# A change to a kernel

A Trainium2 kernel in Tile. Each change is traced through the code before it is run; then its result is given, and at the end why.

## The inputs

From the reference program:

~~~python
D_MODEL = 1024
BATCH = 1
SEQ = 1024
DEPTH = 2
N_MIXERS = 2
N_RWKV_LAYERS = (DEPTH + N_MIXERS - 1) // N_MIXERS
N_DIFF_LAYERS = DEPTH // N_MIXERS
NORM_EPS = 1e-6
RW_HEAD = 64
RW_HEADS = D_MODEL // RW_HEAD
RW_WIDTH = RW_HEADS * RW_HEAD
RW_N_PROJ = 4
RW_N_MIX = 6
DECAY_LORA = max(32, int(round(1.8 * D_MODEL ** 0.5 / 32)) * 32)
ICLR_LORA = max(32, int(round(1.8 * D_MODEL ** 0.5 / 32)) * 32)
GN_EPS = 64e-5
DA_HEADS = 8
DA_QK_DIM = D_MODEL // DA_HEADS // 2
DA_V_DIM = 2 * DA_QK_DIM
DA_WIDTH = DA_HEADS * DA_V_DIM
DA_SUBLN_EPS = 1e-5
ROPE_THETA = 10000.0
Q_BLOCK = 128
PLE_DIM = 256
kernel_name = 'rwkv7_diffattn_interleaved_trunk'
_drawn_inputs = setup_inputs
def setup_inputs(seed: int = 0) -> dict:
    key = jax.random.key(seed)
    ks = iter(jax.random.split(key, 40))
    nrm = lambda shape, s: jax.random.normal(next(ks), shape, jnp.float32) * s
    NA, NB, D, C = N_RWKV_LAYERS, N_DIFF_LAYERS, D_MODEL, RW_WIDTH
    lin = jnp.linspace(0.0, 1.0, C, dtype=jnp.float32)
    return {
        'x': nrm((BATCH, SEQ, D), 1.0),
        'p': nrm((DEPTH, BATCH, SEQ, PLE_DIM), 1.0),
        'rw_norm': 1.0 + nrm((NA, D), 0.05),
        'rw_mu': jax.random.uniform(next(ks), (NA, RW_N_MIX, D), jnp.float32),
        'rw_w_in': nrm((NA, D, RW_N_PROJ * C), D ** -0.5),
        'rw_w0': (-7.0 + 5.0 * lin ** 0.85 + 0.5)[None, :] + nrm((NA, C), 0.1),
        'rw_w1': nrm((NA, D, DECAY_LORA), D ** -0.5),
        'rw_w2': nrm((NA, DECAY_LORA, C), 0.1 * DECAY_LORA ** -0.5),
        'rw_a0': nrm((NA, C), 0.1),
        'rw_a1': nrm((NA, D, ICLR_LORA), D ** -0.5),
        'rw_a2': nrm((NA, ICLR_LORA, C), 0.3 * ICLR_LORA ** -0.5),
        'rw_k_k': 0.85 + nrm((NA, C), 0.05),
        'rw_k_a': 1.0 + nrm((NA, C), 0.05),
        'rw_r_k': nrm((NA, RW_HEADS, RW_HEAD), 0.1),
        'rw_ln_w': 1.0 + nrm((NA, C), 0.05),
        'rw_ln_b': nrm((NA, C), 0.02),
        'rw_w_out': nrm((NA, C, D), C ** -0.5),
        'da_norm': 1.0 + nrm((NB, D), 0.05),
        'da_w_in': nrm((NB, D, 4 * DA_HEADS * DA_QK_DIM + 2 * DA_WIDTH), D ** -0.5),
        'da_lq1': nrm((NB, DA_QK_DIM), 0.1),
        'da_lk1': nrm((NB, DA_QK_DIM), 0.1),
        'da_lq2': nrm((NB, DA_QK_DIM), 0.1),
        'da_lk2': nrm((NB, DA_QK_DIM), 0.1),
        'da_subln': 1.0 + nrm((NB, DA_V_DIM), 0.05),
        'da_w_out': nrm((NB, DA_WIDTH, D), DA_WIDTH ** -0.5),
        'pe_norm': 1.0 + nrm((DEPTH, D), 0.05),
        'pe_w_gate': nrm((DEPTH, D, D), D ** -0.5),
        'pe_w_proj': nrm((DEPTH, PLE_DIM, D), PLE_DIM ** -0.5),
        'final_norm': 1.0 + nrm((D,), 0.05),
    }
def setup_inputs(seed=0):
    import zlib
    import numpy as np
    out = dict(_drawn_inputs(seed))
    spreads = {}
    factors = {'rw_w1': 8.0,
     'rw_w2': 8.0,
     'rw_a0': 3.151,
     'rw_k_k': 3.187,
     'rw_ln_w': 2.747,
     'rw_ln_b': 5.623,
     'da_lq1': 8.0,
     'da_lk1': 8.0,
     'da_lq2': 6.653,
     'da_lk2': 8.0,
     'da_subln': 3.692,
     'pe_norm': 4.604}
    for name, (base, spread) in spreads.items():
        noise = np.random.default_rng([zlib.crc32(name.encode()), seed]).standard_normal(out[name].shape)
        drawn = base * np.exp(spread * noise) if base else spread * noise
        out[name] = __import__('jax').numpy.asarray(drawn.astype(out[name].dtype))
    for name, factor in factors.items():
        out[name] = (out[name] * factor).astype(out[name].dtype)
    return out
~~~

## The kernel

This version passes the check below. Parts that the changes do not touch are left out, as marked.

~~~python
import math
from contextlib import ExitStack
import numpy as np
import concourse.bass as bass
import concourse.tile as tile
from concourse import bass_utils, mybir
from concourse.masks import make_identity
from concourse._compat import with_exitstack
F32 = mybir.dt.float32
F32R = mybir.dt.float32r
BF16 = mybir.dt.bfloat16
I32 = mybir.dt.int32
# ... lines 13 to 15 left out
PSUM = bass.MemoryType.PSUM
DRAM = bass.MemoryType.DRAM
P = 128
D = 1024
SEQ = 1024
KT = D // P
NT = SEQ // P
L = 64
NCH = SEQ // L
# ... lines 25 to 30 left out
def trunk(ctx: ExitStack, tc: tile.TileContext, A, out, stop=None):
    nc = tc.nc
    V, S, G, T = nc.vector, nc.scalar, nc.gpsimd, nc.tensor
    cp = ctx.enter_context(tc.tile_pool(name="const", bufs=1, reuse_waits="tile"))
    dp = ctx.enter_context(tc.tile_pool(name="scratch", bufs=1, space=DRAM))
    ident = cp.tile([P, P], F32, name="ident")
# ... lines 37 to 40 left out
    pp_d = [dp.tile([SEQ, D], F32, name=f"pp_d{i}") for i in range(2)]
# ... lines 42 to 45 left out
    def rsqrt(y, a, t):
        V.tensor_scalar(out=y.bitcast(I32), in0=a.bitcast(I32), scalar1=1, scalar2=None,
                        op0=ALU.arith_shift_right)
        V.tensor_scalar(out=y.bitcast(I32), in0=y.bitcast(I32), scalar1=-1.0,
                        scalar2=float(0x5F3759DF), op0=ALU.mult, op1=ALU.add)
        for _ in range(3):
            V.tensor_tensor(out=t, in0=y, in1=y, op=ALU.mult)
            V.scalar_tensor_tensor(out=t, in0=t, scalar=-0.5, in1=a, op0=ALU.mult, op1=ALU.mult)
            V.scalar_tensor_tensor(out=y, in0=t, scalar=1.5, in1=y, op0=ALU.add, op1=ALU.mult)
    def mean_eps(ms, ss, n, eps):
        V.tensor_scalar(out=ms, in0=ss, scalar1=1.0 / n, scalar2=eps, op0=ALU.mult, op1=ALU.add)
    def split(hi, lo, src, lo_eng=None):
        S.activation(hi, src, AF.Copy)
        (lo_eng or G).tensor_tensor(out=lo, in0=src, in1=hi.bitcast(F32), op=ALU.subtract)
    def mm3(ps, ah, al, bh, bl, start, stop):
        T.matmul(ps, lhsT=ah, rhs=bh, start=start, stop=False)
        T.matmul(ps, lhsT=ah, rhs=bl, start=False, stop=False)
        T.matmul(ps, lhsT=al, rhs=bh, start=False, stop=stop)
# ... lines 64 to 76 left out
    NB = lambda nm, **k: tc.tile_pool(name=nm, bufs=1, reuse_waits="tile", **k)
    NP = lambda nm: tc.tile_pool(name=nm, bufs=1, space=PSUM, reuse_waits="tile")
    def ple_load(ly, mk):
        ph, wh = [], []
        for kt in range(2):
            for lst, src, nm in ((ph, A["pT"], "p"), (wh, A["pwp"], "wp")):
                r = mk(f"{nm}{ly}{kt}", F32)
                nc.sync.dma_start(out=r, in_=src[ly, :, kt])
                h, lo = mk(f"{nm}h{ly}{kt}", F32R), mk(f"{nm}l{ly}{kt}", F32R)
# ... lines 86 to 88 left out
    def ple_half(pp, ly, i, hf, ops, mk, mb=4):
        ph, wh = ops
        ts_, hs = slice(i * P, (i + 1) * P), slice(hf * 512, hf * 512 + 512)
        ps = pp.tile([P, 512], F32, tag="mm", name=f"pps{ly}{i}{hf}", bufs=mb)
        for kt in range(2):
# ... lines 94 to 98 left out
        for hf in range(2):
            ple_half(pp, ly, i, hf, ops, mk)
    with NB("ab") as ab, NP("psab") as pp:
        hT = ab.tile([P, KT, SEQ + 1], F32, name="hT")
# ... lines 103 to 109 left out
        G.tensor_scalar(out=ha0, in0=vec["a0"], scalar1=0.5, scalar2=None, op0=ALU.mult)
        hka = ab.tile([P, KT], F32, name="hka")
        G.tensor_scalar(out=hka, in0=vec["k_a"], scalar1=0.5, scalar2=None, op0=ALU.mult)
        hka1 = ab.tile([P, KT], F32, name="hka1")
        G.tensor_scalar(out=hka1, in0=vec["k_a"], scalar1=-0.5, scalar2=1.0, op0=ALU.mult, op1=ALU.add)
        half = lambda hf: slice(hf * 512, hf * 512 + 512)
        def xslot(nm, n=512):
# ... lines 117 to 123 left out
        def make_xm(g, kt, hf):
            h, lo = xslot(f"xm{g}_{kt}_{hf}")
# ... lines 126 to 137 left out
        def wload(nm, src):
            r = wraw(nm + "r")
            nc.sync.dma_start(out=r, in_=src)
            h, lo = wpair(nm)
            split(h, lo, r)
            return h, lo
        def dense_T(g, src, xm, ev, nxt, tick=lambda: None):
            new = [None, None]
            for jp in range(KT // 2):
                w = [wload(f"w{g}_{2 * jp + q}", src[2 * jp + q].rearrange("p k c -> p (k c)")) for q in range(2)]
                for hf in range(2):
                    for q in range(2):
                        ps = pp.tile([P, 512], F32, tag="mm", name=f"d{g}{2 * jp + q}{hf}", bufs=4)
                        for kt in range(KT):
                            cs = slice(kt * P, (kt + 1) * P)
# ... lines 153 to 159 left out
        with NB("pl") as pl:
# ... lines 161 to 168 left out
            def xnorm(ts, xs):
# ... lines 170 to 174 left out
                cs = slice(ts[0], ts[-1] + 1)
# ... lines 176 to 180 left out
                        ps = pp.tile([P, 4, P], F32, tag="tr", name=f"xtr{i}_{hf}", bufs=2)
# ... lines 182 to 186 left out
            def hsplit(hf):
                for kt in range(KT):
                    h, lo = xslot(f"hs{kt}{hf}", 513)
# ... lines 190 to 208 left out
            for nm, cf in (("c", cA), ("p", cB)):
# ... lines 210 to 214 left out
                h, lo = wpair("lws" + nm)
# ... lines 216 to 218 left out
        with NB("cpool") as cpl:
# ... lines 220 to 224 left out
            with NB("lo") as lw:
# ... lines 226 to 229 left out
                def lora(hf):
                    ps = pp.tile([P, 512], F32, tag="aux", name=f"hid{hf}", bufs=2)
                    for kt in range(KT):
                        cs = slice(kt * P, (kt + 1) * P)
                        h, lo = hs[hf][kt]
# ... lines 235 to 240 left out
                def decay(i):
                    sg = lw.tile([P, D], F32, tag="sg", name=f"dec{i}", bufs=2)
# ... lines 243 to 248 left out
                        ps = pp.tile([P, 4, 2, L], F32, tag="tr", name=f"cs{i}{hf}", bufs=2)
# ... lines 250 to 264 left out
            with NB("kr") as a3:
                def tmp(nm):
                    return a3.tile([P, HC, L], F32, tag="tmp", name=nm, bufs=6)
                def ev_k(j, hf, ps):
# ... lines 269 to 294 left out
                    sq = tmp(f"kks{j}{hf}")
                    S.activation(sq, kk, AF.Square)
                    pt = pp.tile([P, 8, L], F32, tag="tr", name=f"kst{j}{hf}", bufs=2)
# ... lines 298 to 320 left out
        tip_cm = tc.tile_pool(name="tip", bufs=1, reuse_waits="tile", side="right")
        tip = tip_cm.__enter__()
        tis = [tip.tile([P, 32, L], F32, name=f"ti{q}") for q in range(4)]
        with NB("iv") as iv:
            def inv4(tag, nm):
                return iv.tile([P, 32, 32], F32, tag=tag, name=nm, bufs=1)
            def inv_steps():
                for q in range(4):
# ... lines 329 to 382 left out
                    for hf in range(2):
                        hs_ = slice(hf * 16, hf * 16 + 16)
                        for st in range(2):
                            o = 64 * st
                            pg = pp.tile([P, 16, 32], F32, tag="tr", name=f"pg{q}{hf}{st}", bufs=2)
# ... lines 388 to 394 left out
                            po = pp.tile([P, 16, 32], F32, tag="tr", name=f"po{q}{hf}{st}", bufs=2)
# ... lines 396 to 404 left out
            def ev_g(j, hf, ps):
                e = ab.tile([P, 512], F32, tag="xmt", name=f"ge{j}{hf}", bufs=3)
                S.activation(e, ps, AF.Tanh, scale=0.5)
                V.tensor_scalar(out=e, in0=e, scalar1=0.5, scalar2=0.5, op0=ALU.mult, op1=ALU.add)
# ... lines 409 to 411 left out
            for q in range(4):
                wv = [wload(f"wv{q}{k2}", A["wv"][q, k2].rearrange("p k c -> p (k c)")) for k2 in range(2)]
                for i in range(NT):
                    x_ = xm[i // 4]
                    ts_ = slice((i % 4) * P, (i % 4 + 1) * P)
                    ps = pp.tile([P, 512], F32, tag="mm", name=f"v{q}{i}", bufs=4)[:, 0:256]
                    for kt in range(KT):
                        cs = slice((kt % 4) * 256, (kt % 4) * 256 + 256)
                        mm3(ps, x_[kt][0][:, ts_], x_[kt][1][:, ts_], wv[kt // 4][0][:, cs], wv[kt // 4][1][:, cs],
                            kt == 0, kt == KT - 1)
# ... lines 422 to 427 left out
            dense_T(3, A["wT"][2], new, ev_g, None, lambda: tick(3))
            tick(1000)
    def slot(nm):
        t = de.tile([P, 2, D], F32R, tag="r", name=nm, bufs=RB)
        return t[:, 0], t[:, 1]
    def wrow(nm, src, own=None, scale=None, lo_eng=None):
        r = de.tile([P, D], F32, tag="raw", name=nm + "r", bufs=RAW)
        nc.sync.dma_start(out=r, in_=src)
        if own is None:
            h, lo = slot(nm)
        elif isinstance(own, tuple):
            h, lo = own
        else:
            h = own.tile([P, D], F32R, name=nm + "h")
            lo = own.tile([P, D], F32R, name=nm + "l")
        if scale is None:
            split(h, lo, r, lo_eng)
        else:
            S.activation(h, r, AF.Copy, scale=scale)
            V.scalar_tensor_tensor(out=lo, in0=r, scalar=scale, in1=h.bitcast(F32), op0=ALU.mult, op1=ALU.subtract)
# ... lines 448 to 456 stand in the diff
        mmask = co.tile([P, 2, P], F32, name="mmask")
        nc.sync.dma_start(out=mmask, in_=A["mmask"])
        state = []
        for st in range(2):
            s_ = co.tile([P, 4, P], F32, name=f"state{st}")
            G.memset(s_, 0.0)
            state.append(s_)
        rks = co.tile([P, KT, 2], F32, name="rks")
        G.memset(rks, 0.0)
        for h in range(2):
            hs = slice(h * 64, h * 64 + 64)
            G.tensor_copy(out=rks[hs, :, h], in_=vec["r_k"][hs])
        lnw = d.tile([P, D], F32, name="lnw")
        nc.sync.dma_start(out=lnw, in_=A["lnw"].to_broadcast([P, D]))
        kview = lambda t: t.rearrange("p (k t) -> p k t", t=P)
        dt_ = lambda tag, nm, bufs=1, dt=F32: d.tile([P, D], dt, tag=tag, name=nm, bufs=bufs)
        units = {}
        def stage1(st, c):
            px = st
            j0 = 4 * st
            u = f"{st}_{c}"
            kkr = co.tile([P, 4, P], F32, tag="kkr", name="kkr" + u, bufs=NU)
            kb = co.tile([P, 4, P], F32, tag="kb", name="kb" + u, bufs=2)
            oc = slice((1 - px) * L, (1 - px) * L + L)
# ... lines 481 to 488 left out
            def bonus():
                pr = co.tile([P, 4, L], F32, tag="prod", name="pr" + u, bufs=1)
                G.tensor_tensor(out=pr, in0=kkr[:, :, oc], in1=kb[:, :, oc], op=ALU.mult)
                pt = pp.tile([P, 512], F32, tag="t", name="prt" + u, bufs=2)
                for p_ in range(4):
                    T.matmul(pt[0:L, 2 * p_:2 * p_ + 2], lhsT=pr[:, p_], rhs=rks[:, j0 + p_], start=True, stop=True)
                po = (c % 2) * 64
                S.copy(bon[po:po + 64, c // 2, st * 8:st * 8 + 8], pt[0:L, 0:8])
            def turn():
# ... lines 498 to 500 left out
                pt = pp.tile([P, 4, P], F32, tag="t", name="kbt" + u, bufs=2)
# ... lines 502 to 512 left out
        def chain_x(st, c):
# ... lines 514 to 520 left out
            px_ = pp.tile([P, 4, 2, L], F32, tag="xy", name="xy" + u, bufs=2)
# ... lines 522 to 530 left out
            if c < NCH - 1:
                spl = co.tile([P, 4, L], F32, tag="spl", name="spl" + u, bufs=2)
                for h in range(2):
                    hs = slice(h * 64, h * 64 + 64)
                    G.tensor_tensor(out=spl[hs], in0=state[st][hs, :, hs],
                                    in1=plast[hs, j0:j0 + 4, c:c + 1].to_broadcast([64, 4, L]), op=ALU.mult)
            x = co.tile([P, 4, 2, L], F32, tag="x", name="x" + u, bufs=2)
            S.copy(x[xs_], px_[xs_])
            ctx_c[st] = (xs_, ys_, vu, px_, spl, x)
        def chain_u(st, c):
            xs_, ys_, vu, px_, spl, x = ctx_c[st]
            ti = tis[c // 4]
            pu = pp.tile([P, 4, 2, L], F32, tag="us", name=f"u{st}_{c}", bufs=2)
            for p_ in range(4):
                for h in range(2):
                    T.matmul(pu[xs_, p_, h], lhsT=ti[xs_, (c % 4) * 8 + h * 4 + p_], rhs=x[xs_, p_, h],
                             start=True, stop=True)
            V.tensor_tensor(out=vu[xs_], in0=pu[xs_],
                            in1=rn[xs_, c].rearrange("p h j -> p j h").unsqueeze(3).to_broadcast([64, 4, 2, L]),
                            op=ALU.mult)
        def chain_s(st, c):
            xs_, ys_, vu, px_, spl, x = ctx_c[st]
            kkr, kbn, m = units.pop((st, c))
            px = st
            rc = slice((1 - px) * L, (1 - px) * L + L)
            if c < NCH - 1:
                pS = pp.tile([P, 4, L], F32, tag="us", name=f"s{st}_{c}", bufs=2)
                for h in range(2):
                    hs = slice(h * 64, h * 64 + 64)
                    for p_ in range(4):
                        T.matmul(pS[hs, p_], lhsT=kbn[:, p_, hs], rhs=vu[:, p_, h], start=True, stop=True)
                    V.tensor_tensor(out=state[st][hs, :, hs], in0=pS[hs], in1=spl[hs], op=ALU.add)
            for p_ in range(4):
                for h in range(2):
                    T.matmul(px_[ys_, p_, h], lhsT=m[:, h, p_, rc], rhs=vu[:, p_, h],
                             start=False, stop=True, skip_group_check=True)
            po = (c % 2) * 64
            S.copy(D1[c // 2]["y"][po:po + 64, st * 512:st * 512 + 512], px_[ys_].rearrange("p j h l -> p (j h l)"))
        D1 = {}
        wo = []
# ... lines 571 to 578 stand in the diff
            w = D1[i]
            rows = slice(i * P, (i + 1) * P)
            y = w["y"]
            def load():
                w["v"] = dt_("vn", f"vn{i}")
                nc.sync.dma_start(out=w["v"], in_=v_d[rows, :])
                w["sg"] = kview(dt_("sg", f"sg{i}"))
                nc.sync.dma_start(out=w["sg"], in_=sg_d[:, :, rows].rearrange("j p t -> p j t"))
                w["x"] = dt_("xr", f"xr{i}")
                nc.sync.dma_start(out=w["x"], in_=A["x"][rows, :])
            def norm():
                y3 = y.rearrange("p (h l) -> p h l", l=L)
                st = d.tile([P, 4, 16], F32, tag="gst", name=f"gst{i}", bufs=2)
                V.tensor_reduce(out=st[:, 0], in_=y3, axis=AX.X, op=ALU.add)
                V.tensor_scalar(out=st[:, 0], in0=st[:, 0], scalar1=-1.0 / L, scalar2=None, op0=ALU.mult)
                V.tensor_tensor(out=y3, in0=y3, in1=st[:, 0].unsqueeze(2).to_broadcast([P, 16, L]), op=ALU.add)
                sq = dt_("sq", f"ysq{i}")
                S.activation(sq, y, AF.Square)
                w["st"], w["sq"] = st, sq
            def norm2():
                st, sq, vn = w["st"], w["sq"], w["v"]
                y3 = y.rearrange("p (h l) -> p h l", l=L)
                V.tensor_reduce(out=st[:, 1], in_=sq.rearrange("p (h l) -> p h l", l=L), axis=AX.X, op=ALU.add)
                mean_eps(st[:, 1], st[:, 1], L, 64e-5)
                rsqrt(st[:, 2], st[:, 1], st[:, 3])
                V.tensor_tensor(out=y3, in0=y3, in1=st[:, 2].unsqueeze(2).to_broadcast([P, 16, L]), op=ALU.mult)
                G.tensor_tensor(out=y, in0=y, in1=lnw, op=ALU.mult)
                v3 = vn.rearrange("p (h l) -> p h l", l=L)
                G.tensor_tensor(out=v3, in0=v3, in1=bon[:, i].unsqueeze(2).to_broadcast([P, 16, L]), op=ALU.mult)
                V.tensor_tensor(out=y, in0=y, in1=vn, op=ALU.add)
                w["gh"] = kview(dt_("gh", f"gh{i}", 2, F32R))
                w["gl"] = kview(dt_("gl", f"gl{i}", 2, F32R))
                w["ps"] = [None, None]
            def turn(hf):
                yg, gh, gl = w["sg"], w["gh"], w["gl"]
                ps = pp.tile([P, 4, P], F32, tag="t", name=f"ytr{i}{hf}", bufs=2)
                hs = slice(hf * 4, hf * 4 + 4)
# ... lines 616 to 621 left out
            def mms(hf, k0):
                gh, gl = w["gh"], w["gl"]
                cs = slice(hf * 512, hf * 512 + 512)
                if k0 == 0:
                    w["ps"][hf] = pp.tile([P, 512], F32, tag="mm", name=f"op{i}{hf}", bufs=2)
# ... lines 627 to 629 left out
                if k0 + 2 == KT:
                    V.tensor_tensor(out=w["x"][:, cs], in0=w["ps"][hf], in1=w["x"][:, cs], op=ALU.add)
                    if hf == 1:
                        nc.sync.dma_start(out=h1_d[rows, :], in_=w["x"])
                        sq = dt_("sq", f"h1sq{i}")
                        S.activation(sq, w["x"], AF.Square, accum_out=ss1[:, i:i + 1])
            def mk(hf, k0):
                return lambda: mms(hf, k0)
            m0, m1 = [[(mk(hf, k0), 1280) for k0 in range(0, KT, 2)] for hf in range(2)]
# ... lines 639 to 653 left out
        for f, _ in stage1(0, 0) + stage1(1, 0):
            f()
        later = [[] for _ in range(NCH + 6)]
        ptags = [("y", 3)] * 2 + [("sg", 1), ("vn", 1)] + [("gh", 2)] * 2 + [("gl", 2)] * 2
        rawt = [("xr", 1), ("sq", 1)]
        def pmk(nm, dt):
            tag, n = (ptags if dt is F32R else rawt).pop(0)
            if dt is F32:
                rawt.append((tag, n))
            return dt_(tag, nm, n, dt)
        pw1 = ple_load(1, pmk)
        for kt in range(KT):
            wo_row(kt)
        def stp(nm):
            return co.tile([P, 512], F32, tag="pst", name=nm, bufs=2)
        def ple1(i, hf):
            return lambda: ple_half(pp, 1, i, hf, pw1, stp, 2)
        for i in range(NT):
            later[i // 4] += [(ple1(i, hf), 1280) for hf in range(2)]
        for c in range(NCH):
            if c % 2 == 0:
                D1[c // 2] = {"y": dt_("y", f"y{c // 2}", 3)}
            work = weave(stage1(0, c + 1) + stage1(1, c + 1) if c + 1 < NCH else [], later[c])
            tot = sum(x[1] for x in work)
            def fill(budget):
                while work and budget > 0:
                    f, cost = work.pop(0)
                    f()
                    budget -= cost
            chain_x(0, c)
            chain_x(1, c)
            fill(tot * 0.4)
            chain_u(0, c)
            chain_u(1, c)
            fill(tot * 0.3)
            chain_s(0, c)
            chain_s(1, c)
            fill(1e9)
            if c % 2:
                for x, pc in enumerate(d1_pieces(c // 2)):
                    later[c + 1 + x - (x > 0 and c == NCH - 1)].extend(pc)
        co_cm.__exit__(None, None, None)
        tip_cm.__exit__(None, None, None)
# ... lines 697 to 795 stand in the diff
                        T.transpose(ps[:, k2, q], n2s[q][:, kt * P:(kt + 1) * P], ident)
                    pf = ps[:, k2].rearrange("p q t -> p (q t)")
                    g = vec["da_norm"][:, kt:kt + 1]
                    h_, l_ = hT2[kt][0][:, ts_], hT2[kt][1][:, ts_]
# ... lines 800 to 814 stand in the diff
        return
    DH = 8
    with tc.tile_pool(name="at", bufs=1, reuse_waits="tile") as at, tc.tile_pool(name="psat", bufs=1, space=PSUM, reuse_waits="tile") as pp:
        rc = at.tile([P, NT, 32], F32, name="rc")
        nc.sync.dma_start(out=rc, in_=A["rcos"])
        rsn = at.tile([P, NT, 32], F32, name="rsn")
        nc.sync.dma_start(out=rsn, in_=A["rsin"])
        cmf = at.tile([P, 4, L], F32, tag="rp2", name="cmf", bufs=2).rearrange("p a l -> p (a l)")[:, 0:P]
        nc.sync.dma_start(out=cmf, in_=A["causal"])
        cmb = at.tile([P, P], BF16, name="cmb")
        V.tensor_copy(out=cmb, in_=cmf)
        idb = at.tile([P, P], BF16, name="idb")
        V.tensor_copy(out=idb, in_=ident)
        lamt = at.tile([P, 4, L], F32, tag="rp2", name="lamt", bufs=2)
        nc.sync.dma_start(out=lamt.rearrange("p a l -> p (a l)"), in_=A["lam"].to_broadcast([P, 4 * L]))
        lr = at.tile([P, 2], F32, name="lr")
        for q in range(2):
            V.tensor_tensor(out=lamt[:, 2 * q], in0=lamt[:, 2 * q], in1=lamt[:, 2 * q + 1], op=ALU.mult)
            V.tensor_reduce(out=lr[:, q:q + 1], in_=lamt[:, 2 * q], axis=AX.X, op=ALU.add)
        S.activation(lr, lr, AF.Exp)
        nlam = at.tile([P, 1], F32, name="nlam")
        V.tensor_tensor(out=nlam, in0=lr[:, 1:2], in1=lr[:, 0:1], op=ALU.subtract)
# ... lines 837 to 842 stand in the diff
            hh, ll = slot(f"dw{h}{k4}")
            split(hh, ll, r, lo_eng)
            H[h]["w"].append((hh, ll))
        def head(h):
            H[h] = dict(
                w=[], rp={}, sg={}, ob={},
                k1=at.tile([P, 2, SEQ], F32R, tag="k1", name=f"k1_{h}", bufs=2),
                k2=at.tile([P, SEQ], F32R, tag="k2", name=f"k2_{h}", bufs=2),
                vh=at.tile([P, NT, P], F32, tag="vh", name=f"vh{h}", bufs=2),
                st=at.tile([P, 3, NT], F32, tag="ost", name=f"ost{h}", bufs=2))
        def pmm(h, i, part):
            c = H[h]
            w = c["w"]
            ts_ = slice(i * P, (i + 1) * P)
            if part == 0:
                c["ps"] = pp.tile([P, 512], F32, tag="mm", name=f"qkv{h}{i}", bufs=2)
            ps = c["ps"]
            for kt in range(4 * part, 4 * part + 4):
                cs = slice((kt % 2) * 512, (kt % 2) * 512 + 512)
                mm3(ps, hT2[kt][0][:, ts_], hT2[kt][1][:, ts_], w[kt // 2][0][:, cs], w[kt // 2][1][:, cs],
                    kt == 0, kt == KT - 1)
# ... lines 864 to 866 left out
            t1 = at.tile([P, 4, L], F32, tag="rp1", name=f"rp{h}{i}", bufs=3)
            t2 = at.tile([P, 4, L], F32, tag="rp2", name=f"rq{h}{i}", bufs=2)
            half = lambda t: t.rearrange("p a (b l) -> p a b l", b=2)
            co4 = rc[:, i].unsqueeze(1).unsqueeze(1).to_broadcast([P, 4, 2, 32])
            si4 = rsn[:, i].unsqueeze(1).unsqueeze(1).to_broadcast([P, 4, 2, 32])
            V.tensor_tensor(out=half(t1), in0=half(p3), in1=co4, op=ALU.mult)
            V.tensor_tensor(out=half(t2), in0=half(p3), in1=si4, op=ALU.mult)
            S.copy(c["vh"][:, i], ps[:, 256:384])
            sg = at.tile([P, P], F32, tag="sg", name=f"sg{h}{i}", bufs=12)
            S.activation(sg, ps[:, 384:512], AF.Tanh, scale=0.5)
            V.scalar_tensor_tensor(out=sg, in0=sg, scalar=1.0, in1=ps[:, 384:512], op0=ALU.add, op1=ALU.mult)
            G.tensor_tensor(out=t1[:, :, 0:32], in0=t1[:, :, 0:32], in1=t2[:, :, 32:64], op=ALU.subtract)
            G.tensor_tensor(out=t1[:, :, 32:64], in0=t1[:, :, 32:64], in1=t2[:, :, 0:32], op=ALU.add)
            c["rp"][i] = t1
            c["sg"][i] = sg
        def qkt(h, i):
            c = H[h]
            pt = pp.tile([P, 2, 2, P], F32, tag="tr", name=f"qkt{h}{i}", bufs=2)
# ... lines 885 to 890 left out
            k1, k2 = c["k1"], c["k2"]
# ... lines 892 to 898 left out
        def scores(h, i):
            c = H[h]
            k1, k2 = c["k1"], c["k2"]
# ... lines 902 to 904 left out
            l_ = at.tile([P, 2], F32, tag="l", name=f"l{h}{i}", bufs=4)
            for m in range(2):
                me = slice(64 * m, 64 * m + 64)
                ps = pp.tile([P, SEQ], F32, tag="sc", name=f"sc{h}{i}{m}", bufs=2)
                for b0 in range(0, n, 512):
                    b1 = min(max(n, b0 + 256), b0 + 512)
                    T.matmul(ps[:, b0:b1], lhsT=q1[:, m, ts_], rhs=k1[:, m, b0:b1], start=True, stop=False)
                    if b1 >= n:
                        T.matmul(ps[:, ts_], lhsT=idb, rhs=cmb, start=False, stop=False)
                    T.matmul(ps[:, b0:b1], lhsT=q1[me, m, ts_], rhs=k2[me, b0:b1], start=False, stop=True)
                mx = at.tile([P, 1], F32, tag="mx", name=f"mx{h}{i}{m}", bufs=4)
                V.tensor_reduce(out=mx, in_=ps[:, 0:n], axis=AX.X, op=ALU.max)
                V.tensor_scalar(out=mx, in0=mx, scalar1=-0.125, scalar2=None, op0=ALU.mult)
                e = at.tile([P, SEQ], F32, tag="e", name=f"e{h}{i}{m}", bufs=3)
                S.activation(e[:, 0:n], ps[:, 0:n], AF.Exp, scale=0.125, bias=mx, accum_out=l_[:, m:m + 1])
                es.append(e)
            c[i] = (es, l_)
        def combine(h, i):
            c = H[h]
            n = (i + 1) * P
            es, l_ = c[i]
            r = at.tile([P, 2], F32, tag="r2", name=f"r{h}{i}", bufs=4)
            V.reciprocal(r, l_)
            V.scalar_tensor_tensor(out=r[:, 1:2], in0=r[:, 1:2], scalar=l_[:, 0:1], in1=nlam,
                                   op0=ALU.mult, op1=ALU.mult)
            V.scalar_tensor_tensor(out=es[0][:, 0:n], in0=es[1][:, 0:n], scalar=r[:, 1:2], in1=es[0][:, 0:n],
                                   op0=ALU.mult, op1=ALU.add)
            c[i] = (es[0], r)
        def values(h, i):
            c = H[h]
            e, r = c.pop(i)
            aT = []
            for k0 in range(0, i + 1, 4):
                k1 = min(k0 + 4, i + 1)
                pt = pp.tile([P, 4, P], F32, tag="tr", name=f"at{h}{i}{k0}", bufs=2)
                for kb in range(k0, k1):
                    T.transpose(pt[:, kb - k0], e[:, kb * P:(kb + 1) * P], ident)
                a_ = at.tile([P, 4, P], F32, tag="aT", name=f"aT{h}{i}{k0}", bufs=3)
                V.tensor_copy(out=a_[:, 0:k1 - k0], in_=pt[:, 0:k1 - k0])
                aT.append(a_)
# ... lines 945 to 951 stand in the diff
            S.activation(sq, ob, AF.Square, accum_out=c["st"][:, 0, i:i + 1])
        def finish(h, i0):
            c = H[h]
            st = c["st"]
            cs = slice(i0, i0 + 4)
            mean_eps(st[:, 0, cs], st[:, 0, cs], P, 1e-5)
            rsqrt(st[:, 1, cs], st[:, 0, cs], st[:, 2, cs])
            V.tensor_scalar(out=st[:, 1, cs], in0=st[:, 1, cs], scalar1=0.5 * (1.0 - LI), scalar2=None, op0=ALU.mult)
            for i in range(i0, i0 + 4):
# ... lines 961 to 1059 stand in the diff
                pref(i + 1)
            EE[i] = proj_N(pp, f"fg{i}", *EE[i], wg)
            postf(i)
def _consts():
    tri = np.zeros((P, P), np.float32)
    for b in range(2):
        tri[b * L:(b + 1) * L, b * L:(b + 1) * L] = np.triu(np.full((L, L), -math.exp(-0.5), np.float32))
    strict = np.triu(np.ones((L, L), np.float32), 1)
    incl = np.triu(np.ones((L, L), np.float32))
    half = [np.concatenate(p, 1) for p in ((strict, incl), (incl, strict))]
    mm = np.stack([np.concatenate([h, h], 0) for h in half], 1)
    causal = np.where(np.arange(P)[None, :] <= np.arange(P)[:, None], 0.0, NEG).astype(np.float32)
    pos = np.arange(SEQ, dtype=np.float32)
    inv = (1.0 / (np.float32(10000.0) ** (np.arange(0, 64, 2, dtype=np.float32) / np.float32(64)))).astype(np.float32)
    ang = (pos[:, None] * inv[None, :]).astype(np.float32)
    c, s = np.cos(ang).astype(np.float32), np.sin(ang).astype(np.float32)
    tok = lambda a: a.reshape(NT, P, 32).transpose(1, 0, 2)
    return {"tri": tri, "mmask": mm, "causal": causal,
            "rcos": tok(c), "rsin": tok(s)}
def _arrays(inp):
    a = {k: np.asarray(v) for k, v in inp.items()}
    vec = lambda t: t.reshape(KT, P).T
    rows = lambda w: w.reshape(-1, P, w.shape[-1]).transpose(1, 0, 2)
# ... lines 1083 to 1085 left out
    w = a["rw_w_in"][0].reshape(KT, P, 4, KT, P)
    wv = a["rw_w_in"][0].reshape(2, 4, P, 4, 4, 256)[:, :, :, 2]
    dw = a["da_w_in"][0]
    r = {
        "x": a["x"][0],
        "vecs": np.stack([vec(c) for c in cols], 1),
        "pT": a["p"][:, 0].transpose(0, 2, 1).reshape(2, 2, P, SEQ).transpose(0, 2, 1, 3),
        "pwp": a["pe_w_proj"].reshape(2, 2, P, D).transpose(0, 2, 1, 3),
        "wa": rows(np.concatenate([a["rw_w1"][0], a["rw_a1"][0]], 1)),
# ... lines 1095 to 1121 left out
~~~

## The check

Each version is built for the chip and then run in the instruction-level simulator with its race detector on. The run must end, and the outputs must be finite and agree with the reference within bounds. A version can fail by a data race, a semaphore race, a deadlock, NaN or inf, wrong values, a read of memory that it has not written, or a refusal by the build. The simulator fills memory that was never written with NaN and refuses most reads of bytes that still belong to an earlier tile. Tile gives a tile its slot at its first write; tiles of one tag take their slots in the order in which the code first writes them, while other ready work may be reordered; a deadlock over slots is found when the kernel is built.

## Change 1, to the kernel above

~~~diff
--- before.py
+++ after.py
@@ -448,9 +448,63 @@
         return h, lo
     def gate_row(ly, kt, own=None):
         return wrow(f"pwg{ly}{kt}", A["pwg"][ly, :, kt], own, vec[f"pe{ly}"][:, kt:kt + 1])
+    def bcast(pool, nm, src):
+        t = pool.tile([P, D], F32, name=nm)
+        nc.sync.dma_start(out=t, in_=src.to_broadcast([P, D]))
+        return t
+    def stats(pool, nm):
+        return pool.tile([P, 1], F32, tag="st1", name=nm, bufs=8)
+    def rms_rs(pool, nm, ss, n, eps):
+        ms, rs, t = stats(pool, nm + "m"), stats(pool, nm + "r"), stats(pool, nm + "t")
+        mean_eps(ms, ss, n, eps)
+        rsqrt(rs, ms, t)
+        return rs
+    def transpose_split(pp, nm, src, hi, lo, scale=None, tag="tr"):
+        for hf in range(2):
+            ps = pp.tile([P, 4, P], F32, tag=tag, name=f"{nm}{hf}", bufs=2)
+            for q in range(4):
+                T.transpose(ps[:, q], src[:, (hf * 4 + q) * P:(hf * 4 + q + 1) * P], ident)
+            h_, l_ = hi(hf), lo(hf)
+            if scale is None:
+                S.activation(h_, ps, AF.Copy)
+                V.tensor_tensor(out=l_, in0=ps, in1=h_.bitcast(F32), op=ALU.subtract)
+            else:
+                S.activation(h_, ps, AF.Copy, scale=scale)
+                V.scalar_tensor_tensor(out=l_, in0=ps, scalar=scale, in1=h_.bitcast(F32),
+                                       op0=ALU.mult, op1=ALU.subtract)
+    def proj_N(pp, nm, ah, al, w, tag="mm", bufs=4, by_row=False):
+        pss = [pp.tile([P, 512], F32, tag=tag, name=f"{nm}{hf}", bufs=bufs) for hf in range(2)]
+        order = [(hf, kt) for kt in range(KT) for hf in range(2)] if by_row else [
+            (hf, kt) for hf in range(2) for kt in range(KT)]
+        for hf, kt in order:
+            cs = slice(hf * 512, hf * 512 + 512)
+            mm3(pss[hf], ah[:, kt], al[:, kt], w[kt][0][:, cs], w[kt][1][:, cs], kt == 0, kt == KT - 1)
+        return pss
+    def ple_tail(mk, pool, nm, pss, h, pp_src):
+        th = mk("sq", nm + "th")
+        ppt = mk("vn", nm + "pp")
+        nc.sync.dma_start(out=ppt, in_=pp_src)
+        for hf in range(2):
+            cs = slice(hf * 512, hf * 512 + 512)
+            S.activation(th[:, cs], pss[hf], AF.Tanh, scale=0.5)
+            V.scalar_tensor_tensor(out=th[:, cs], in0=th[:, cs], scalar=1.0, in1=ppt[:, cs], op0=ALU.add, op1=ALU.mult)
+            V.scalar_tensor_tensor(out=h[:, cs], in0=th[:, cs], scalar=0.5, in1=h[:, cs], op0=ALU.mult, op1=ALU.add)
+        ss = stats(pool, nm + "ss")
+        S.activation(th, h, AF.Square, accum_out=ss)
+        return ss
+    h2_d = dp.tile([SEQ, D], F32, name="h2_d")
+    o_d = dp.tile([SEQ, D], F32, name="o_d")
+    def tiles(pool, **bufs):
+        def mk(tag, nm, dt=F32):
+            return pool.tile([P, D], dt, tag=tag, name=nm, bufs=bufs[tag])
+        return mk
+    kview = lambda t: t.rearrange("p (k t) -> p k t", t=P)
     NU = 4
     ss1 = cp.tile([P, NT], F32, name="ss1")
     h1_d = dp.tile([SEQ, D], F32, name="h1_d")
+    dw = ctx.enter_context(NB("dw"))
+    def big(kt, x, nm, dt=F32R):
+        return dw.tile([P, D], dt, tag=f"b{kt}{x}", name=nm, bufs=1)
     with NB("d") as d, NP("psco") as pp:
         co_cm = NB("core")
         co = co_cm.__enter__()
@@ -571,8 +625,7 @@
         def wo_row(kt):
             r = dt_("xr" if kt % 2 else "sq", f"rwo{kt}r")
             nc.sync.dma_start(out=r, in_=A["rwo"][:, kt])
-            h = d.tile([P, D], F32R, name=f"rwo{kt}h")
-            lo = d.tile([P, D], F32R, name=f"rwo{kt}l")
+            h, lo = big(kt, 0, f"rwo{kt}h"), big(kt, 1, f"rwo{kt}l")
             split(h, lo, r, V)
             wo.append((h, lo))
         def d1_pieces(i):
@@ -697,99 +750,41 @@
         RB = 7
         RAW = 2
         de = ctx.enter_context(NB("de", side="right"))
+        d2_cm = NB("d2")
+        d2 = d2_cm.__enter__()
         wg = []
-        tail = [p for x in later[NCH:] for p in x]
-        for n, (f, _) in enumerate(tail):
-            f()
-            if n % 2 and len(wg) < RB:
-                wg.append(gate_row(0, len(wg)))
-    if stop == "B":
-        return
-    def bcast(pool, nm, src):
-        t = pool.tile([P, D], F32, name=nm)
-        nc.sync.dma_start(out=t, in_=src.to_broadcast([P, D]))
-        return t
-    def stats(pool, nm):
-        return pool.tile([P, 1], F32, tag="st1", name=nm, bufs=8)
-    def rms_rs(pool, nm, ss, n, eps):
-        ms, rs, t = stats(pool, nm + "m"), stats(pool, nm + "r"), stats(pool, nm + "t")
-        mean_eps(ms, ss, n, eps)
-        rsqrt(rs, ms, t)
-        return rs
-    def transpose_split(pp, nm, src, hi, lo, scale=None):
-        for hf in range(2):
-            ps = pp.tile([P, 4, P], F32, tag="tr", name=f"{nm}{hf}", bufs=2)
-            for q in range(4):
-                T.transpose(ps[:, q], src[:, (hf * 4 + q) * P:(hf * 4 + q + 1) * P], ident)
-            h_, l_ = hi(hf), lo(hf)
-            if scale is None:
-                S.activation(h_, ps, AF.Copy)
-                V.tensor_tensor(out=l_, in0=ps, in1=h_.bitcast(F32), op=ALU.subtract)
-            else:
-                S.activation(h_, ps, AF.Copy, scale=scale)
-                V.scalar_tensor_tensor(out=l_, in0=ps, scalar=scale, in1=h_.bitcast(F32),
-                                       op0=ALU.mult, op1=ALU.subtract)
-    def proj_N(pp, nm, ah, al, w):
-        pss = []
-        for hf in range(2):
-            cs = slice(hf * 512, hf * 512 + 512)
-            ps = pp.tile([P, 512], F32, tag="mm", name=f"{nm}{hf}", bufs=4)
-            for kt in range(KT):
-                mm3(ps, ah[:, kt], al[:, kt], w[kt][0][:, cs], w[kt][1][:, cs], kt == 0, kt == KT - 1)
-            pss.append(ps)
-        return pss
-    def ple_tail(mk, pool, nm, pss, h, pp_src):
-        th = mk("sq", nm + "th")
-        ppt = mk("vn", nm + "pp")
-        nc.sync.dma_start(out=ppt, in_=pp_src)
-        for hf in range(2):
-            cs = slice(hf * 512, hf * 512 + 512)
-            S.activation(th[:, cs], pss[hf], AF.Tanh, scale=0.5)
-            V.scalar_tensor_tensor(out=th[:, cs], in0=th[:, cs], scalar=1.0, in1=ppt[:, cs], op0=ALU.add, op1=ALU.mult)
-            V.scalar_tensor_tensor(out=h[:, cs], in0=th[:, cs], scalar=0.5, in1=h[:, cs], op0=ALU.mult, op1=ALU.add)
-        ss = stats(pool, nm + "ss")
-        S.activation(th, h, AF.Square, accum_out=ss)
-        return ss
-    h2_d = dp.tile([SEQ, D], F32, name="h2_d")
-    o_d = dp.tile([SEQ, D], F32, name="o_d")
-    def tiles(pool, **bufs):
-        def mk(tag, nm, dt=F32):
-            return pool.tile([P, D], dt, tag=tag, name=nm, bufs=bufs[tag])
-        return mk
-    kview = lambda t: t.rearrange("p (k t) -> p k t", t=P)
-    db = ctx.enter_context(NB("db"))
-    hT2 = [[db.tile([P, D], F32R, tag=f"hT{kt}{x}", name=f"hT{kt}{x}", bufs=1) for x in "hl"] for kt in range(KT)]
-    with tc.tile_pool(name="d2", bufs=1, reuse_waits="tile") as d, tc.tile_pool(name="psd", bufs=1, space=PSUM, reuse_waits="tile") as pp:
-        mk = tiles(d, y=2, vn=2, sg=3, h=3, sq=1, gh=2, gl=2)
-        wg.append(gate_row(0, RB, d))
-        D2 = {}
+        def gate_w():
+            kt = len(wg)
+            wg.append(gate_row(0, kt, None if kt < RB else tuple(d2.tile([P, D], F32R, name=f"wg7{x}") for x in "hl")))
+        D2, hT2 = {}, []
         def pre2(i):
-            h1 = mk("h", f"h1b{i}")
+            h1 = d2.tile([P, D], F32, tag="h", name=f"h1b{i}", bufs=3)
             nc.sync.dma_start(out=h1, in_=h1_d[i * P:(i + 1) * P, :])
             rs = rms_rs(d, f"pe{i}", ss1[:, i:i + 1], D, 1e-6)
-            n = mk("y", f"n{i}")
+            n = dt_("y", f"n{i}", 3) if i < 2 else dt_("sg" if i % 2 else "xr", f"n{i}")
             V.tensor_scalar(out=n, in0=h1, scalar1=rs, scalar2=None, op0=ALU.mult)
-            gh = kview(mk("gh", f"ph{i}", F32R))
-            gl = kview(mk("gl", f"pl{i}", F32R))
-            transpose_split(pp, f"ptr{i}", n, lambda hf: gh[:, hf * 4:hf * 4 + 4], lambda hf: gl[:, hf * 4:hf * 4 + 4])
+            gh = kview(dt_("gh", f"ph{i}", 2, F32R))
+            gl = kview(dt_("gl", f"pl{i}", 2, F32R))
+            transpose_split(pp, f"ptr{i}", n, lambda hf: gh[:, hf * 4:hf * 4 + 4], lambda hf: gl[:, hf * 4:hf * 4 + 4],
+                            tag="t")
             D2[i] = (h1, gh, gl)
         def mms2(i):
             h1, gh, gl = D2[i]
-            D2[i] = (h1, proj_N(pp, f"pg{i}", gh, gl, wg))
+            D2[i] = (h1, proj_N(pp, f"pg{i}", gh, gl, wg, ("mm", "xy")[i % 2], 2, i == NT - 1))
         def post2(i):
             h1, pss = D2[i]
             rows = slice(i * P, (i + 1) * P)
-            ss = ple_tail(mk, d, f"ple0{i}", pss, h1, pp_d[0][rows, :])
+            ss = ple_tail(lambda tag, nm: dt_(tag, nm), d, f"ple0{i}", pss, h1, pp_d[0][rows, :])
             nc.sync.dma_start(out=h2_d[rows, :], in_=h1)
             rs = rms_rs(d, f"da{i}", ss, D, 1e-6)
-            n2 = mk("sg", f"n2{i}")
+            n2 = dt_("y", f"n2{i}", 3)
             V.tensor_scalar(out=n2, in0=h1, scalar1=rs, scalar2=None, op0=ALU.mult)
             D2[i] = n2
         def turn2(i):
             ts_ = slice((i - 1) * P, (i + 1) * P)
             n2s = (D2.pop(i - 1), D2.pop(i))
             for kp in range(KT // 2):
-                ps = pp.tile([P, 2, 2, P], F32, tag="tr", name=f"htr{i}{kp}", bufs=2)
+                ps = pp.tile([P, 2, 2, P], F32, tag="us", name=f"htr{i}{kp}", bufs=2)
                 for k2 in range(2):
                     kt = kp * 2 + k2
                     for q in range(2):
@@ -800,15 +795,37 @@
                     S.activation(h_, pf, AF.Copy, scale=g)
                     V.scalar_tensor_tensor(out=l_, in0=pf, scalar=g, in1=h_.bitcast(F32),
                                            op0=ALU.mult, op1=ALU.subtract)
+        def run(pieces):
+            for f, _ in pieces:
+                f()
+        t6 = later[NCH]
+        n6 = 6
+        run(t6[:n6])
+        for _ in range(3):
+            gate_w()
+        run(t6[n6:])
+        for _ in range(3):
+            gate_w()
+        m1, t7 = later[NCH + 1][:4], later[NCH + 1][4:]
+        run(m1)
         pre2(0)
-        for i in range(NT):
+        gate_w()
+        gate_w()
+        mms2(0)
+        run(t7)
+        run(later[NCH + 2])
+        pre2(1)
+        post2(0)
+        hT2 += [(big(kt, 0, f"hT{kt}h"), big(kt, 1, f"hT{kt}l")) for kt in range(KT)]
+        for i in range(1, NT):
             if i + 1 < NT:
                 pre2(i + 1)
             mms2(i)
-            if i % 2 == 0 and i:
+            if i % 2 == 0:
                 turn2(i - 1)
             post2(i)
         turn2(NT - 1)
+        d2_cm.__exit__(None, None, None)
     if stop == "D":
         nc.sync.dma_start(out=out["h1"], in_=h1_d)
         nc.sync.dma_start(out=out["h2"], in_=h2_d)
@@ -837,6 +854,8 @@
         V.tensor_scalar(out=nlam, in0=nlam, scalar1=-LI, scalar2=None, op0=ALU.add)
         H = {}
         q1 = at.tile([P, 2, SEQ], F32R, name="q1")
+        sub = at.tile([P, 1], F32, name="sub")
+        nc.sync.dma_start(out=sub, in_=A["subln"])
         def wload2(h, k4, lo_eng):
             r = de.tile([P, D], F32, tag="raw", name=f"dw{h}{k4}r", bufs=RAW)
             nc.sync.dma_start(out=r, in_=A["dqkvg"][h, k4])
@@ -945,7 +964,7 @@
             po = pp.tile([P, P], F32, tag="mm", name=f"av{h}{i}", bufs=2)
             for kb in range(i + 1):
                 T.matmul(po, lhsT=aT[kb // 4][:, kb % 4], rhs=c["vh"][:, kb], start=(kb == 0), stop=(kb == i))
-            ob = at.tile([P, P], F32, tag="ob", name=f"o{h}{i}", bufs=6)
+            ob = at.tile([P, P], F32, tag="ob", name=f"o{h}{i}", bufs=8)
             S.activation(ob, po, AF.Copy, scale=r[:, 0:1])
             c["ob"][i] = ob
             sq = at.tile([P, P], F32, tag="osq", name=f"os{h}{i}", bufs=1)
@@ -961,99 +980,129 @@
                 ob = c["ob"].pop(i)
                 V.scalar_tensor_tensor(out=ob, in0=ob, scalar=st[:, 1, i:i + 1], in1=c["sg"].pop(i),
                                        op0=ALU.mult, op1=ALU.mult)
-                nc.sync.dma_start(out=o_d[i * P:(i + 1) * P, h * P:(h + 1) * P], in_=ob)
+                if h == DH - 1:
+                    c.setdefault("o7", {})[i] = ob
+                else:
+                    nc.sync.dma_start(out=o_d[i * P:(i + 1) * P, h * P:(h + 1) * P], in_=ob)
+        wo, EE, h3 = [], {}, [None] * NT
+        def wo_row(kt):
+            wo.append(wrow(f"dwo{kt}", A["dwo"][:, kt],
+                           None if kt < RB else (big(0, 0, "dwo7h"), big(0, 1, "dwo7l")), lo_eng=V if kt in (4, 6) else G))
+        def eturn(i):
+            og = big(1, i % 2, f"og{i}", F32)
+            nc.sync.dma_start(out=og[:, 0:7 * P], in_=o_d[i * P:(i + 1) * P, 0:7 * P])
+            h3[i] = big(4 + i // 2, i % 2, f"h3{i}", F32)
+            nc.sync.dma_start(out=h3[i], in_=h2_d[i * P:(i + 1) * P, :])
+            gh, gl = kview(big(2 + i % 2, 0, f"oh{i}")), kview(big(2 + i % 2, 1, f"ol{i}"))
+            for k0, k1 in ((0, 4), (4, 7)):
+                ps = pp.tile([P, 4, P], F32, tag="tr", name=f"otr{i}{k0}", bufs=2)
+                for kt in range(k0, k1):
+                    T.transpose(ps[:, kt - k0], og[:, kt * P:(kt + 1) * P], ident)
+                pv = ps[:, 0:k1 - k0]
+                S.activation(gh[:, k0:k1], pv, AF.Copy, scale=sub)
+                V.scalar_tensor_tensor(out=gl[:, k0:k1], in0=pv, scalar=sub, in1=gh[:, k0:k1].bitcast(F32),
+                                       op0=ALU.mult, op1=ALU.subtract)
+            EE[i] = (gh, gl)
+        def emm(i, hf):
+            gh, gl = EE[i]
+            cs = slice(hf * 512, hf * 512 + 512)
+            ps = pp.tile([P, 512], F32, tag="mm", name=f"do{i}{hf}", bufs=2)
+            for kt in range(7):
+                mm3(ps, gh[:, kt], gl[:, kt], wo[kt][0][:, cs], wo[kt][1][:, cs], kt == 0, kt == 6)
+            V.tensor_tensor(out=h3[i][:, cs], in0=ps, in1=h3[i][:, cs], op=ALU.add)
+        def emm7(i, ob):
+            pt = pp.tile([P, P], F32, tag="tr", name=f"o7{i}", bufs=2)
+            T.transpose(pt, ob, ident)
+            g7 = at.tile([P, 2, P], F32R, tag="rp1", name=f"g7{i}", bufs=3)
+            S.activation(g7[:, 0], pt, AF.Copy, scale=sub)
+            V.scalar_tensor_tensor(out=g7[:, 1], in0=pt, scalar=sub, in1=g7[:, 0].bitcast(F32),
+                                   op0=ALU.mult, op1=ALU.subtract)
+            for hf in range(2):
+                cs = slice(hf * 512, hf * 512 + 512)
+                ps = pp.tile([P, 512], F32, tag="mm", name=f"do7{i}{hf}", bufs=2)
+                mm3(ps, g7[:, 0], g7[:, 1], wo[7][0][:, cs], wo[7][1][:, cs], True, True)
+                V.tensor_tensor(out=h3[i][:, cs], in0=ps, in1=h3[i][:, cs], op=ALU.add)
+            sq = at.tile([P, SEQ], F32, tag="e", name=f"h3sq{i}", bufs=3)
+            S.activation(sq, h3[i], AF.Square, accum_out=ss1[:, i:i + 1])
         pend = []
-        wo = []
         def step(ph, ah, i):
+            last = ph == DH
             if ah >= 0:
                 scores(ah, i)
-            if ph < DH:
+            if not last:
                 pmm(ph, i, 0)
                 if i == NT - 1 and ph + 1 < DH:
                     wload2(ph + 1, 3, V)
+            else:
+                for kt in ((3, 4, 5, 6), (7,))[i] if i < 2 else ():
+                    wo_row(kt)
+                if i:
+                    emm(i - 1, 0)
             late = pend[:]
             del pend[:]
             for f in late:
                 f()
             if ah >= 0:
                 combine(ah, i)
-            if ph < DH:
+            if not last:
                 pmm(ph, i, 1)
                 if i and i % 2 == 0:
                     qkt(ph, i - 2)
                 if i == NT - 1:
                     pend.append(lambda: qkt(ph, i - 1))
-                if 2 <= i < 5 and ph + 1 < DH:
-                    if i == 2:
-                        head(ph + 1)
-                    wload2(ph + 1, i - 2, G)
+                if 2 <= i < 5:
+                    if ph + 1 < DH:
+                        if i == 2:
+                            head(ph + 1)
+                        wload2(ph + 1, i - 2, G)
+                    else:
+                        wo_row(i - 2)
             else:
-                wo.append(wrow(f"dwo{i}", A["dwo"][:, i], None if i < RB else hslot(0, "dwo7")))
+                if i == 0:
+                    eturn(0)
+                else:
+                    emm(i - 1, 1)
+                if i + 1 < NT:
+                    eturn(i + 1)
             if ah >= 0:
                 pend.append(lambda: values(ah, i))
                 if i % 4 == 3:
                     pend.append(lambda: finish(ah, i - 3))
-        def hslot(kt, nm):
-            return tuple(db.tile([P, D], F32R, tag=f"hT{kt}{x}", name=nm + x, bufs=1) for x in "hl")
         head(0)
         for k4 in range(4):
             wload2(0, k4, V if k4 % 2 else G)
         for h in range(DH + 1):
             for i in range(NT):
                 step(h, h - 1, i)
+        emm(NT - 1, 0)
         for f in pend:
             f()
-    if stop == "L1":
-        nc.sync.dma_start(out=out["o"], in_=o_d)
-        return
-    with tc.tile_pool(name="e", bufs=1, reuse_waits="tile") as d, tc.tile_pool(name="pse", bufs=1, space=PSUM, reuse_waits="tile") as pp:
-        mk = tiles(d, gh=2, gl=2, vn=3, sq=1)
-        sub = d.tile([P, 1], F32, name="sub")
-        nc.sync.dma_start(out=sub, in_=A["subln"])
-        og = [d.tile([P, D], F32, tag="og", name=f"og{i}", bufs=NT) for i in range(NT)]
+        emm(NT - 1, 1)
         for i in range(NT):
-            nc.sync.dma_start(out=og[i], in_=o_d[i * P:(i + 1) * P, :])
-        EE = {}
-        def pre(i):
-            gh = kview(mk("gh", f"oh{i}", F32R))
-            gl = kview(mk("gl", f"ol{i}", F32R))
-            transpose_split(pp, f"otr{i}", og[i], lambda hf: gh[:, hf * 4:hf * 4 + 4],
-                            lambda hf: gl[:, hf * 4:hf * 4 + 4], scale=sub)
-            h2 = mk("vn", f"h2b{i}")
-            nc.sync.dma_start(out=h2, in_=h2_d[i * P:(i + 1) * P, :])
-            EE[i] = (h2, gh, gl)
-        def post(i):
-            h2, pss = EE.pop(i)
-            for hf in range(2):
-                cs = slice(hf * 512, hf * 512 + 512)
-                V.tensor_tensor(out=og[i][:, cs], in0=pss[hf], in1=h2[:, cs], op=ALU.add)
-            sq = mk("sq", f"h3sq{i}")
-            S.activation(sq, og[i], AF.Square, accum_out=ss1[:, i:i + 1])
+            emm7(i, H[DH - 1]["o7"][i])
+    with NB("e") as d, NP("pse") as pp:
+        wg = [gate_row(1, i, d) for i in range(NT)]
+        fin = slot("fin")[0].bitcast(F32)
+        nc.sync.dma_start(out=fin, in_=A["fnorm"].to_broadcast([P, D]))
+        nf = [0, 0]
+        def mk(tag, nm):
+            if tag == "sq":
+                return d.tile([P, D], F32, tag="sq", name=nm, bufs=1)
+            nf[0] += 1
+            return big(0, nf[0] % 2, nm, F32)
         def pref(i):
             rs = rms_rs(d, f"pf{i}", ss1[:, i:i + 1], D, 1e-6)
-            n = mk("vn", f"nf{i}")
-            V.tensor_scalar(out=n, in0=og[i], scalar1=rs, scalar2=None, op0=ALU.mult)
-            gh = kview(mk("gh", f"fh{i}", F32R))
-            gl = kview(mk("gl", f"fl{i}", F32R))
+            n = big(1, i % 2, f"nf{i}", F32)
+            V.tensor_scalar(out=n, in0=h3[i], scalar1=rs, scalar2=None, op0=ALU.mult)
+            gh, gl = kview(big(2 + i % 2, 0, f"fh{i}")), kview(big(2 + i % 2, 1, f"fl{i}"))
             transpose_split(pp, f"ftr{i}", n, lambda hf: gh[:, hf * 4:hf * 4 + 4], lambda hf: gl[:, hf * 4:hf * 4 + 4])
             EE[i] = (gh, gl)
         def postf(i):
             rows = slice(i * P, (i + 1) * P)
-            ss = ple_tail(mk, d, f"ple1{i}", EE.pop(i), og[i], pp_d[1][rows, :])
+            ss = ple_tail(mk, d, f"ple1{i}", EE.pop(i), h3[i], pp_d[1][rows, :])
             rs = rms_rs(d, f"fn{i}", ss, D, 1e-6)
-            V.scalar_tensor_tensor(out=og[i], in0=og[i], scalar=rs, in1=fin, op0=ALU.mult, op1=ALU.mult)
-            nc.sync.dma_start(out=out[rows, :] if not isinstance(out, dict) else out["out"][rows, :], in_=og[i])
-        pre(0)
-        wg = []
-        for i in range(NT):
-            if i + 1 < NT:
-                pre(i + 1)
-            h2, gh, gl = EE[i]
-            EE[i] = (h2, proj_N(pp, f"do{i}", gh, gl, wo))
-            post(i)
-            wg.append(gate_row(1, i, hslot(i + 1, f"wg1{i}") if i + 1 < KT else d))
-        fin = slot("fin")[0].bitcast(F32)
-        nc.sync.dma_start(out=fin, in_=A["fnorm"].to_broadcast([P, D]))
+            V.scalar_tensor_tensor(out=h3[i], in0=h3[i], scalar=rs, in1=fin, op0=ALU.mult, op1=ALU.mult)
+            nc.sync.dma_start(out=out[rows, :] if not isinstance(out, dict) else out["out"][rows, :], in_=h3[i])
         pref(0)
         for i in range(NT):
             if i + 1 < NT:
~~~

### Trace

1. The diff, hunk by hunk.
 - The helpers move up. `transpose_split` gains `tag`, and `proj_N` gains `tag`, `bufs`, `by_row`. `h2_d` and `o_d` move. A new pool `dw` has `big(kt, x, ...)`, tags `b{kt}{x}`, bufs 1.
 - `wo_row` puts the `rwo` weights in `big(kt, 0/1)`.
 - The tail of recurrent tiles 6 and 7 is interleaved with `pre2`, `mms2`, `post2`. These and `turn2` now live in pool `d` (tags `y`, `sg`, `xr`, `gh`, `gl`, `sq`, `vn`, `st1`), in `d2`, and in PSUM pool `psco` (tags `t`, `mm`, `xy`, `us`). `hT2` moves to `big`.
 - Attention: `sub` is loaded early and `ob` has 8 buffers.
 - Head 7 stays on chip as `o7`. `eturn`, `emm`, `emm7` do the output projection inside the last phase, using `big` tags, PSUM `tr` and `mm`, and `at` tags `rp1` and `e`.
 - The final pool `e` holds `wg`, with `fin`, `pref` and `postf` on `h3`.

2. PSUM of `psco`. The printed tags are `t`, `xy`, `us`, `mm`, each bufs 2 and each tile one 2 KiB bank (512 fp32): 4 × 2 = 8 banks. The Trainium skill's PSUM page gives 8 banks per partition. `mms2` asks for `mm` or `xy` with bufs 2, `turn2` for `us`, `transpose_split` for `t`. No printed line adds a bank.

3. Which pieces stand in `later[16..18]`? The line is `later[c + 1 + x - (x > 0 and c == NCH - 1)].extend(pc)`.
 - Tile 6 (c=13): x=0,1,2,3 goes to 14, 15, 16, 17.
 - Tile 7 (c=15): x=0 goes to 16, x=1 to 16, x=2 to 17, x=3 to 18.
 - So `later[16]` holds piece list 2 of tile 6, then lists 0 and 1 of tile 7. `later[17]` holds list 3 of tile 6, then list 2 of tile 7. `later[18]` holds list 3 of tile 7.
 - The return of `d1_pieces` is left out. The printed `m0, m1` are four calls each, and `n6 = 6` fits two turns plus `m0`; `later[NCH + 1][:4]` named `m1` fits the four `m1` calls of tile 6. Whatever the exact split, the last list of tile 7 holds its last `mms(1, 6)`, which stores `h1_d` and fills `ss1[:, 7:8]`.

4. `gate_w` counts: 3 + 3 + 2 = 8. kt 0 to 6 take `slot` (RB = 7), and kt 7 takes the `d2` pair. All eight are written before `mms2(0)`. The name `wg` exists before the first call. Closed.

5. Does `pre2(0)` overwrite live data? `n0` takes the `y` slot after y5, y6, y7, so that of y5, whose tile is finished. `ph0` takes a `gh` slot of a tile no younger than 6, and `m1` of tile 6 has been issued. `gh7` is first written in its turn. All of these are released by work already written. Closed.

6. PSUM tag `mm` around `mms2(0)`. The written order is `run(m1)`, `pre2(0)`, `mms2(0)`, `run(t7)`, `run(later[NCH + 2])`, `pre2(1)`, `post2(0)`.
 - `mms2(0)` calls `proj_N(pp, "pg0", gh, gl, wg, "mm", 2, False)`: `pg00` and `pg01`, two tiles of tag `mm` with bufs 2. They take both slots once op60 and op61 are consumed.
 - Then tile 7 runs `w["ps"][hf] = pp.tile([P, 512], F32, tag="mm", name=f"op{i}{hf}", bufs=2)`: `op70`, and later `op71`.
 - `op70` needs the slot of `pg00` or of `pg01`, and `op71` is first written after `op70`. Who reads the `pg` tiles? Only `S.activation(th[:, cs], pss[hf], AF.Tanh, scale=0.5)` in `ple_tail`, called by `post2(0)`, which is written after both runs.
 - Question: can the scheduler bring that Tanh forward, as it may with ready work?

7. The Tanh's destination is `th = mk("sq", nm + "th")`, and here `mk` is `lambda tag, nm: dt_(tag, nm)`. So `ple00th` is a tile of pool `d`, tag `sq`, bufs 1, and the Tanh on half 0 is its first write.
 - Tile 7 ends with `sq = dt_("sq", f"h1sq{i}")`, then `S.activation(sq, w["x"], AF.Square, accum_out=ss1[:, i:i + 1])`: same pool, same tag, one slot, written earlier in the code. Tiles of one tag are first written in code order, so `ple00th` comes after `h1sq7`.
 - `h1sq7` reads `w["x"]` after `V.tensor_tensor(out=w["x"][:, cs], in0=w["ps"][hf], ...)` for hf 1, hence after `op71` is accumulated.
 - The chain: `op70`/`op71` wait for `pg00`/`pg01` to be released; that release waits for the Tanh into `ple00th`; that waits for the `sq` slot and for `h1sq7`; that waits for `op71`. The circle closes.

8. Could the hidden split break the circle? If `op70` had been written before `mms2(0)`, the `mm` order would be op70, pg00, pg01, op71. Then pg01 takes the slot op70 leaves, and op71 still needs pg00 or pg01 released. For no circle, `op71` would have to be written before `pg01`. But `mms(1, ·)` of tile 7 belongs to its last list, and the four calls run ahead are those of tile 6. The left-out lines 627 to 629 lie between the `op` tile call and the add, so they do not alter the tag.

9. Later trips of stage D. i=1 uses `xy`, i=2 `mm`, i=3 `xy`. `post2(i)` follows `mms2(i)` with no further `mm` user between, so those trips have no such circle. `hT2` tiles are first written in `turn2(1)` at i=2, after every `rwo` reader in `big`. `n2_0` and `n2_1` are popped there, within three `y` slots.

10. The last phase, briefly. `wo_row(7)` takes `big(0, 0/1)`, the slot of `hT2[0]`, whose readers `pmm(7, ·)` are all written earlier. `h3[i]` uses `big(4 + i // 2, i % 2)`, eight distinct tags. `og` alternates in `b10`/`b11`. `ob` with 8 buffers keeps all eight `o7` tiles of head 7. `emm7` runs after the pending `finish`, so `o7` is filled. In stage E, `mk` and `pref` reuse `big` tags 0 to 3 in written order. `o_d` rows are read only in columns 0 to 7·128, those of heads 0 to 6. Nothing here precedes step 7's circle.

11. Weighing. The circle between the two `mm` banks held by `pg00`/`pg01` and the single `sq` slot follows from printed tags and written order and does not depend on timing. It would be found when the slots are assigned, before any value is computed. The remaining doubt is the left-out piece lists. The forecast is a deadlock found at build.

Verdict before the run: it deadlocks (chance of passing: 8 in 100).

### Result

The version deadlocked.

~~~text
DeadlockException: Deadlock detected!
Tile ple01pp_9630 (needed by I-9631, InstDMACopy from kernel.py::486) is waiting for a slot of tag 'vn' of pool 'd' (bufs=1); all of that tag's slots are held by ple00pp_9500.
Tile h1b3_9658 (needed by I-9659, InstDMACopy from kernel.py::762) is waiting for a slot of tag 'h' of pool 'd2' (bufs=3); all of that tag's slots are held by h1b0_9291, h1b1_9464, h1b2_9544.
Tile dw00_10490 (needed by I-10491, InstActivation from kernel.py::58) is waiting for a slot of tag 'r' of pool 'de' (bufs=7); all of that tag's slots are held by pwg00_9203, pwg01_9208, pwg02_9213, pwg03_9249, pwg04_9254, pwg05_9259, pwg06_9328.
Tile op70_9409 (needed by I-9410, InstMatmult from kernel.py::61) is waiting for a slot of tag 'mm' of pool 'psco' (bufs=2); all of that tag's slots are held by pg00_9337, pg01_9338.
Tile dw02r_10498 (needed by I-10499, InstDMACopy from kernel.py::861) is waiting for a slot of tag 'raw' of pool 'de' (bufs=2); all of that tag's slots are held by dw00r_10488, dw01r_10493.
If the tiles on a line above must be live at the same time, raise bufs= for their tag or give some of them another tag.
  line 1167, in kernel: with tile.TileContext(nc) as tc:
~~~

## Trying a fix

Steps 6 and 7 found this fault: the message's `op70` waits for tag `mm` of `psco`, bufs=2, held by `pg00` and `pg01`, the circle described there. Tile 0's projection must use other banks; `xy` has two, whose chain readers are all written earlier.

~~~diff
--- before.py
+++ after.py
@@ -771,5 +771,5 @@
         def mms2(i):
             h1, gh, gl = D2[i]
-            D2[i] = (h1, proj_N(pp, f"pg{i}", gh, gl, wg, ("mm", "xy")[i % 2], 2, i == NT - 1))
+            D2[i] = (h1, proj_N(pp, f"pg{i}", gh, gl, wg, ("xy", "mm")[i % 2], 2, i == NT - 1))
         def post2(i):
             h1, pss = D2[i]
~~~

`pg00` and `pg01` take the `xy` banks left by chunk 15, so `op70` and `op71` find `mm` free. `pg10` and `pg11` take `mm` after tile 7's adds. The total stays at eight banks. Counted again, `y`, `gh`, `gl`, `sq`, `vn` and `h` are each released by work written earlier. A second fault in the rewritten last phases, or in the left-out piece lists, remains possible, but the printed order shows none, so a pass is likely. Chance of passing: 82 in 100.

The patched version passed the check.

The run confirms that the patched version builds and agrees with the reference; it was not run on a chip. For the check, the patch cures the fault: it exchanges two tags, adds no bank and keeps tile 0's gate projection written ahead of the pieces of tile 7 in `t7` and `later[NCH + 2]`. It gives up no part of the change. Writing `run(t7)` and `run(later[NCH + 2])` before `mms2(0)` would likely mend it too, but would give up that interleaving in the written order.

## Why change 1 failed

The rule is Tile's: tiles of one tag are first written in code order, and a slot is free again only after its tile's last use. A pair that fills a tag therefore must not have its only reader queued, through another tag, behind a tile that needs a tile of the first tag first written after the pair.

Before the change the whole tail ran first. The gate projections came afterwards in a PSUM pool of their own, `psd`, with four `mm` slots, so no tile of the tail stood between a pair and its Tanh.

On a chip. The build stops while the instructions are being ordered, so no program exists and nothing reaches a chip.

The trace in hindsight. The forecast before the first run was right. Steps 6 and 7 decided it, and both hold. Steps 3, 5 and 8 rested partly on the left-out return of `d1_pieces`. The message settles the main doubt of step 8: `op70` did come after the pair. The `sq` link is not printed in the message and stays an inference from the code. The slot claims of steps 9 and 10 match the printed lines, and the later stages passed in the patched version, whose only difference is the tag order.

To carry over. When a new stage is interleaved into an old one's tail and shares its PSUM tag, count the slots held between each accumulation and its written reader, and check whether the reader waits, through its own output tag or otherwise, for a tile that needs those slots.
